# A change to a kernel

A Trainium2 kernel in raw Bass. Each change is traced through the code before it is run; then its result is given, and at the end why.

## The inputs

From the reference program:

~~~python
D_MODEL = 1024
BATCH = 1
SEQ = 256
DEPTH = 2
N_MIXERS = 2
N_REC_LAYERS = (DEPTH + 1) // 2
N_ATT_LAYERS = DEPTH // 2
EPS = 1e-6
D_RNN = D_MODEL
RG_BLOCKS = 4
RG_BW = D_RNN // RG_BLOCKS
CONV_W = 4
RG_C = 8.0
H_ATT = 16
D_QK = 64
D_V = 64
D_LAT = 128
H_IDX = 8
D_IDX = 64
TOPK_MAX = 256
Q_BLOCK = 128
ATT_SCALE = D_QK ** -0.5
IDX_W_SCALE = (H_IDX ** -0.5) * (D_IDX ** -0.5)
ATT_IN_SPLITS = [H_ATT * D_QK,
                 H_ATT * D_QK + D_LAT,
                 H_ATT * D_QK + D_LAT + H_IDX * D_IDX,
                 H_ATT * D_QK + D_LAT + H_IDX * D_IDX + D_IDX]
ATT_IN_DIM = ATT_IN_SPLITS[-1] + H_IDX
NUM_BUCKETS = 32
MAX_DISTANCE = 128
MAX_EXACT = NUM_BUCKETS // 2
D_FF = 4 * D_MODEL
DEPTH_2 = 1
GRID_W = 64
CTX_LEN = 256
D_BRANCH = D_MODEL // 2
NA_HEAD_DIM = 64
NA_HEADS = D_BRANCH // NA_HEAD_DIM
WIN_ROWS = 8
WIN_COLS = 16
Q_COLS = 16
BAND_COLS = min(Q_COLS + WIN_COLS, GRID_W)
SHORT_CONV_W = 3
CONF_CONV_W = 31
N_BRANCH = 3
NEG_INF = -1e30
def setup_inputs(seed=0):
    out = dict(first_inputs(seed))
    for name, value in second_inputs(seed + 1).items():
        if name != "x":
            out[name + "_2"] = value
    return out
def setup_inputs(seed=0):
    import zlib
    import numpy as np
    out = dict(_drawn_inputs(seed))
    spreads = {}
    factors = {'rec_b_a': 8.0,
     'rec_b_x': 8.0,
     'att_kv_norm_g': 7.488,
     'ctx_2': 2.742,
     'q_norm_g_2': 8.0,
     'k_norm_g_2': 8.0,
     'rpb_2': 52.912,
     'conv_conf_b_2': 8.0,
     'ln_conf_g_2': 5.851,
     'ln_conf_b_2': 25.811}
    for name, (base, spread) in spreads.items():
        noise = np.random.default_rng([zlib.crc32(name.encode()), seed]).standard_normal(out[name].shape)
        drawn = base * np.exp(spread * noise) if base else spread * noise
        out[name] = __import__('jax').numpy.asarray(drawn.astype(out[name].dtype))
    for name, factor in factors.items():
        out[name] = (out[name] * factor).astype(out[name].dtype)
    return out
~~~

## The kernel

This version passes the check below. Parts that the changes do not touch are left out, as marked.

~~~python
import math
import numpy as np
import concourse.bass as bass
from concourse import mybir
ACT = mybir.ActivationFunctionType
ALU = mybir.AluOpType
AX = mybir.AxisListType
F32 = mybir.dt.float32
F32R = mybir.dt.float32r
EPS = 1e-6
NEG = -1e30
NRAW = 5
# ... lines 13 to 24 left out
CON_COLS = (("ident", 128), ("causal", 384), ("window", 64),
# ... lines 26 to 28 left out
    at, n = {}, 0
    for name, c in cols:
        at[name] = (n, n + c)
# ... lines 32 to 45 left out
        self.tiles, self.freed, self.owner, self.of, self.i = tiles, [()] * len(tiles), [None] * len(tiles), {}, -1
# ... lines 47 to 60 left out
):
    S = {name: nc.alloc_semaphore("s_" + name) for name in (
        "vec con ri0 ri1 ri2 ri3 x0 x1 x2 x3 raw0 raw1 raw2 raw3 raw4 table cond e w aw0 aw1 bt ctx nb out "
        "mm wh wl negh pad xg sq sqa var rst rs xh xl x rate ratex xr xc tap sg th ig gl a sqr v u ii hs gelu "
        "y yh yl eb silu hr hh hsq hl dn ada cnd qi ki wt rq wi c csq cvar crs ch cl rt sc sel mk kk vv q bm lg "
        "ex pt rc os oh ol cm hch hcl fsq fa fv fpow frs qg hsqr hv hp hy qkh qkl m2 vx zero nbw pre ca tg up "
        "sa scz cgt cv by bb bz byz ybh ybl cf lsum lc lsq lacc lnv lnr rsl ly lt lq ych ycl "
# ... lines 68 to 104 left out
    NEGH = place("negh", [128, 32])
    TINY = place("tiny", [128, 64])
# ... lines 107 to 114 left out
    VAR, RST = TINY[:, 0:2], TINY[:, 2:4]
# ... lines 116 to 125 left out
    ident = cc("ident")
    PSUM = [nc.alloc_psum_tensor(f"ps{i}", [128, 512], F32) for i in range(6)]
    PAIR = nc.alloc_psum_tensor("ps67", [128, 1024], F32)
    MAIN = [Bank(p) for p in PSUM[0:4]]
    AUX = [Bank(p) for p in PSUM[4:6] + [PAIR[:, 0:512], PAIR[:, 512:1024]]]
    chunks, split, whole, at, ends = [], [], {}, {}, {}
# ... lines 132 to 175 left out
        pair([f"gate{2 * j}", f"gate{2 * j + 1}"], rec_w_in, 0, j * 256)
    for j in range(4):
        pair([f"ro{2 * j}", f"ro{2 * j + 1}"], rec_w_out, 0, j * 256)
    plan_mlp(0)
    ATT = len(chunks)
    plan_att()
    MLP1 = len(chunks)
    plan_mlp(1)
    BLOCK2 = len(chunks)
    for name, base in (("k2", 512), ("v2", 1024)):
        for j in range(2):
            rows(name, j, w_in2, base)
    for name, t in CS[::2]:
        pair([f"{name}{t}", f"{name}{t + 1}"], w_in2, 0, BASE[name] + t * 128)
    for j in range(2):
        rows("q2", j, w_in2, 0)
    for name, t in ZS[::2]:
        pair([f"{name}{t}", f"{name}{t + 1}"], w_in2, 0, BASE[name] + t * 128)
    for i, w in ((1, w_out_b), (0, w_out_a), (2, w_out_c)):
        for j in range(4):
            pair([f"m{i}.{2 * j}", f"m{i}.{2 * j + 1}"], w_in2, 0, 5632 + i * 1024 + j * 256)
            c = chunk(4, w[:, j * 256:(j + 1) * 256].rearrange("(k p) c -> p k c", p=128), 1024)
            cut(f"out{i}.{j}", c, lambda raw: raw[:, 0:1024].rearrange("p (k c) -> p k c", k=4))
    for j in range(4):
        pair([f"fo{2 * j}", f"fo{2 * j + 1}"], w_o2, 0, j * 256)
    def raw_of(i):
        c, view = split[i]
        return view(RAW[c % NRAW])
    def parts_of(i):
        shape = raw_of(i).shape
        return [w[i % NW][:, 0:shape[1] * shape[2]].rearrange("p (k c) -> p k c", k=shape[1]) for w in (WH, WL)]
    def ahead(name, lag=0):
        i = at[name]
        h = min(AHEAD_H - lag, 1 + i // 2)
        return i + h + 1, i + min(AHEAD_L - lag, h) + 1
    made = {"h": 0, "l": 0}
    def highs(e, q, upto):
        while made["h"] < min(upto, len(split)):
            i = made["h"]
            c = split[i][0]
            q.wait_ge(S[f"raw{c % NRAW}"], 16 * (c // NRAW + 1))
            if i >= NW:
                q.wait_ge(S["mm"], released[i - NW])
            e.activation(parts_of(i)[0], raw_of(i), ACT.Copy).then_inc(S["wh"], 1)
            made["h"] += 1
    def lows(e, q, upto):
        while made["l"] < min(upto, len(split)):
            i = made["l"]
            q.wait_ge(S["wh"], i + 1)
            e.tensor_tensor(parts_of(i)[1], raw_of(i), f32(parts_of(i)[0]), op=ALU.subtract).then_inc(S["wl"], 1)
            made["l"] += 1
    done, ps, released, turns = {}, {}, {}, {"mm": 0, "main": 0}
    def closing(name, o=None):
        turns["mm"] += 1
        done[name], ps[name] = turns["mm"], o
        return S["mm"]
    def claim(q, bank, *freed):
        for sem, value in bank.freed:
            q.wait_ge(sem, value)
        bank.freed = freed
        return bank.t
    def main(q, *freed):
        turns["main"] += 1
        return claim(q, MAIN[(turns["main"] - 1) % 4], *freed)
    def free(q, freed):
        for sem, value in freed:
            q.wait_ge(sem, done[value] if isinstance(value, str) else value)
    def product(e, q, name, o, xh, xl, th, tl, ks=range(8), first=0, start=True, stop=True, release=True):
        i = at[name]
        H, L = parts_of(i)
        for n, k in enumerate(ks):
            q.wait_ge(S["wh"], i + 1)
            q.wait_ge(*th(k))
            e.matmul(o, H[:, first + n], xh[:, k], start=start and n == 0, stop=False)
            q.wait_ge(*tl(k))
            e.matmul(o, H[:, first + n], xl[:, k], start=False, stop=False)
            q.wait_ge(S["wl"], i + 1)
            ins = e.matmul(o, L[:, first + n], xh[:, k], start=False, stop=stop and n == len(ks) - 1)
        if release:
            ins.then_inc(closing(name, o), 1)
# ... lines 256 to 261 stand in the diff
        q.wait_ge(S["con"], 16)
        e.matmul(p[:, 0:2], SQA[:, 0:128], cc("i1024"), start=True, stop=True)
        e.matmul(p[:, 2:4], SQA[:, 128:256], cc("i1024"), start=True, stop=True).then_inc(closing(f"sum{r}", p), 1)
# ... lines 265 to 273 stand in the diff
                q.wait_ge(S["mm"], done[f"sum{r - 1}"])
            e.activation(SQA[:], src, ACT.Square).then_inc(S["sq"], 1)
            return
        if t > 2:
            q.wait_ge(S["sqa"], 7 * r + t - 2)
        e.activation(SQB[t % 2][:], src, ACT.Square).then_inc(S["sq"], 1)
    def rms_add(e, q, r, t):
        if t:
            q.wait_ge(S["sq"], 8 * r + t + 1)
            if t > 1:
                q.wait_ge(S["sqa"], 7 * r + t - 1)
            e.tensor_tensor(SQA[:], SQA[:], SQB[t % 2][:], op=ALU.add).then_inc(S["sqa"], 1)
    def rms_variance(e, q, r):
        q.wait_ge(S["mm"], done[f"sum{r}"])
        if r:
            q.wait_ge(S["rst"], r)
        e.tensor_scalar(VAR, ps[f"sum{r}"][:, 0:4:2], EPS, None, op0=ALU.add).then_inc(S["var"], 1)
    def rms_power(e, q, r):
        q.wait_ge(S["var"], r + 1)
        if r:
            q.wait_ge(S["mm"], done[f"spread{r - 1}"])
        if r == 3:
            q.wait_ge(S["rq"], 1)
        e.tensor_tensor(RST, VAR, NEGH[:, 0:2], op=ALU.pow).then_inc(S["rst"], 1)
    def x_add(e, q, r, t, src):
        q.wait_ge(S["xl"], 8 * r + t + 1)
        e.tensor_tensor(X[:, t], X[:, t], src, op=ALU.add).then_inc(S["x"], 1)
    def x_low(e, q, r, t, gain):
        q.wait_ge(S["xh"], 8 * r + t + 1)
        e.scalar_tensor_tensor(XL[:, t], X[:, t], gain, f32(XH[:, t]), op0=ALU.mult, op1=ALU.subtract).then_inc(
            S["xl"], 1)
    def x_high(e, q, r, t, gain, free_of):
        q.wait_ge(S["x"], 8 * (r - 1) + t + 1)
        q.wait_ge(S["mm"], done[free_of])
        e.activation(XH[:, t], X[:, t], ACT.Copy, scale=gain).then_inc(S["xh"], 1)
    TM = Slots(TMP)
    for t in range(8):
        TM.take(f"v{t}")
        TM.drop(f"v{t}", (S["v"], t + 1))
    for l in range(2):
        for f in range(32):
            TM.take(f"r{l}.{f}")
            TM.take(f"s{l}.{f}")
            TM.drop(f"r{l}.{f}", (S["hsq"], 32 * l + f + 1))
            TM.drop(f"s{l}.{f}", (S["hl"], 32 * l + f + 1))
            if l and 18 <= f < 26:
                TM.take(f"c{f - 18}")
                TM.drop(f"c{f - 18}", (S["hcl"], f - 17))
        for t in range(8):
            TM.take(f"m{l}.{t}")
            if l and t:
                for i in range(2):
                    TM.take(f"f{t}.{i}")
                    TM.drop(f"f{t}.{i}", (S["fa"], 2 * (t - 1) + i + 1))
            TM.drop(f"m{l}.{t}", (S["x"], 8 * (1 + 2 * l) + t + 1))
    RIW = place("riw", [128, 4, 2, 2, 256], at=[HALF])
    at_r = [ARENA]
    XRP = place("xrp", [128, 8, 260], at=at_r)
    XC = place("xc", [128, 8, 256], at=at_r)
    align(at_r)
    YH = place("yh", [128, 8, 256], F32R, at=at_r)
    YL = place("yl", [128, 8, 256], F32R, at=at_r)
    GL = place("gl", [128, 8, 256], at=at_r)
    RR = place("rr", [128, 8, 256], at=at_r)
    II = place("ii", [128, 8, 256], at=at_r)
    XG = place("xg", [128, 8, 256], at=at_r)
    TH = XRP[:, :, 0:256]
    Z = [SMALL[:, 8 * i:8 * i + 8] for i in range(11)]
    lam, cneg, cpos = vc("lam", 0, 8), Z[9], Z[10]
    def tensor_whole(e, q, name, o, between=None):
        c, view = whole[name]
        w = view(RAW[c % NRAW])
        q.wait_ge(S[f"raw{c % NRAW}"], 16 * (c // NRAW + 1))
        for k in range(8):
            if k == 4 and between:
                between(e, q, 0)
            q.wait_ge(S["xg"], k + 1)
            ins = e.matmul(o, w[:, k], XG[:, k], start=k == 0, stop=k == 7)
        ins.then_inc(closing(name, o), 1)
    def tensor_x(e, q, name, freed, between=None):
# ... lines 354 to 358 left out
    def tensor_block(e, q, n):
        q.wait_ge(S[f"ri{n}"], 32)
        for t in (2 * n, 2 * n + 1):
            for m in range(2):
                o = claim(q, (AUX[2], AUX[3], AUX[0], AUX[1])[2 * (t % 2) + m], (S["sg"], 2 * t + m + 1))[:, 0:256]
# ... lines 364 to 367 left out
                ins.then_inc(closing(f"ri{t}.{m}", o), 1)
    def tensor_mixer(e, q):
        q.wait_ge(S["negh"], 1)
        for _ in range(WARM):
            e.matmul(AUX[3].t[:, 0:128], NEGH[:, 0:1].to_broadcast([128, 128]), NEGH[:, 0:1].to_broadcast([128, 128]),
# ... lines 373 to 582 left out
        scalar_decay(e, q, 0)
        for t in range(1, 8):
            scalar_decay(e, q, t)
            scalar_decay_square(e, q, t - 1)
        scalar_decay_square(e, q, 7)
        for t in range(8):
            q.wait_ge(S["v"], t + 1)
            e.activation(TH[:, t], TH[:, t], ACT.Sqrt).then_inc(S["u"], 1)
        for t in range(4):
            scalar_gelu(e, q, t)
        for t in range(4):
            scalar_y_high(e, q, t)
        for n in (4, 6):
            for t in (n, n + 1):
                scalar_gelu(e, q, t)
            for t in (n, n + 1):
                scalar_y_high(e, q, t)
    at_h = [HALF]
    CB = place("cb", [128, 2, 1024], at=at_h)
    at_aw = at_h[0]
    EB = place("eb", [16, 384], at=at_h)
    RB = place("rb", [32, 16], at=at_h)
    BUCKET = place("bucket", [32, 384], at=at_h)
    at_h = [at_aw]
    AW = [place(f"aw{i}", [128, 1024], at=at_h) for i in range(2)]
    e_dram = nc.dram_tensor("e_scratch", (16, 384), F32, kind="Internal").ap()
    w_dram = nc.dram_tensor("w_scratch", (120, 64, 64), F32, kind="Internal").ap()
    ADA_STEPS = [(n, src) for n in range(24) for src in ((1, 0) if n < 16 else (0,))]
    JUNK = 31
    def lag(f, last):
        return 1 if f == last else 0
    def tensor_ro(e, q):
        for f in range(8):
            o = main(q, (S["x"], f + 1))[:, 0:256]
            product(e, q, f"ro{f}", o, YH, YL, lambda k: (S["yh"], k + 1), lambda k: (S["yl"], k + 1))
        p = claim(q, AUX[2], (S["eb"], 1))
        q.wait_ge(S["table"], 32)
        e.matmul(p[0:16, 0:384], RB[:], BUCKET[:], start=True, stop=True).then_inc(closing("eb", p[0:16, 0:384]), 1)
    def vector_ro(e, q):
        for f in range(8):
            lows(e, q, ahead(f"ro{f}", lag(f, 7))[1])
            q.wait_ge(S["mm"], done[f"ro{f}"])
            x_add(e, q, 0, f, ps[f"ro{f}"])
            x_low(e, q, 1, f, vc("mlp0", f))
            rms_add(e, q, 1, f)
    def scalar_ro(e, q):
        for f in range(8):
            highs(e, q, ahead(f"ro{f}", lag(f, 7))[0])
            x_high(e, q, 1, f, vc("mlp0", f), "gate7")
            rms_square(e, q, 1, f, X[:, f])
        q.wait_ge(S["mm"], done["eb"])
        e.activation(EB[:], backwards(ps["eb"]), ACT.Copy).then_inc(S["eb"], 1)
        q.wait_ge(S["cond"], 16)
        e.activation(CB[:], CB[:], ACT.Silu).then_inc(S["silu"], 1)
    at_h = [ARENA]
    HH = [place("hh0", [128, 32, 256], F32R, at=at_h)]
    HL = [place("hl0", [128, 32, 256], F32R, at=at_h)]
    at_h = [ARENA]
    HH.append(place("hh1", [128, 32, 256], F32R, at=at_h))
    HL.append(place("hl1", [128, 32, 256], F32R, at=at_h))
    HCH = place("hch", [128, 8, 256], F32R, at=[HALF])
    HCL = place("hcl", [128, 8, 256], F32R, at=[HALF + 8192])
    CTX = place("ctx", [128, 8, 256], at=[HALF + 8192])
    def tensor_up(e, q, l, f):
        o = main(q, (S["hr"], 32 * l + f + 1))[:, 0:256]
        product(e, q, f"up{l}.{f}", o, XH, XL, *of_x(1 + 2 * l))
    def tensor_down(e, q, l, j):
        o = {}
        for k in range(4):
            for i in range(2):
                f = 2 * j + i
                if k == 0:
                    o[i] = main(q, (S["dn"], 8 * l + f + 1))[:, 0:256]
                product(e, q, f"dn{l}.{f}.{k}", o[i], HH[l], HL[l],
                        lambda n: (S["hh"], 32 * l + n + 1), lambda n: (S["hl"], 32 * l + n + 1),
                        ks=range(8 * k, 8 * k + 8), start=k == 0, stop=k == 3)
    def tensor_mlp(e, q, l):
        for f in range(32):
            tensor_up(e, q, l, f)
            if f == 0:
                rms_sum_pe(e, q, 1 + 2 * l)
            if f == 1:
                rms_spread_pe(e, q, 1 + 2 * l)
            if l and f == 15:
                rms_sum_pe(e, q, 4)
            if l and f == 16:
                rms_spread_pe(e, q, 4)
        for j in range(4):
            tensor_down(e, q, l, j)
        if l == 0:
            AUX[2].freed = AUX[3].freed = ((S["ada"], JUNK),)
    def scalar_up(e, q, l, f):
        highs(e, q, ahead(f"up{l}.{f}", lag(f, 0))[0])
        if f == 1:
            q.wait_ge(S["mm"], done[f"spread{1 + 2 * l}"])
            if l == 0:
                q.wait_ge(S["gl"], 8)
            else:
                q.wait_ge(S["q"], 8)
            e.activation(RS[:], ps[f"spread{1 + 2 * l}"][:, 0:256], ACT.Square).then_inc(S["rs"], 1)
        r, freed = TM.of[f"r{l}.{f}"]
        q.wait_ge(S["mm"], done[f"up{l}.{f}"])
        free(q, freed)
        e.activation(r[:], ps[f"up{l}.{f}"], ACT.Relu).then_inc(S["hr"], 1)
        q.wait_ge(S["hr"], 32 * l + f + 1)
        e.activation(HH[l][:, f], r[:], ACT.Square).then_inc(S["hh"], 1)
        s, freed = TM.of[f"s{l}.{f}"]
        free(q, freed)
        e.activation(s[:], r[:], ACT.Square).then_inc(S["hsq"], 1)
    def vector_up(e, q, l, f):
        lows(e, q, ahead(f"up{l}.{f}", lag(f, 0))[1])
        if f == 0:
            rms_variance(e, q, 1 + 2 * l)
        q.wait_ge(S["hsq"], 32 * l + f + 1)
        e.tensor_tensor(HL[l][:, f], TM.of[f"s{l}.{f}"][0][:], f32(HH[l][:, f]), op=ALU.subtract).then_inc(S["hl"], 1)
    def vector_down(e, q, l, f):
        q.wait_ge(S["mm"], done[f"dn{l}.{f}.3"])
        q.wait_ge(S["rs"], 2 + 2 * l)
        m, freed = TM.of[f"m{l}.{f}"]
        free(q, freed)
        e.tensor_tensor(m[:], ps[f"dn{l}.{f}.3"], RS[:], op=ALU.mult).then_inc(S["dn"], 1)
        q.wait_ge(S["dn"], 8 * l + f + 1)
        x_add(e, q, 1 + 2 * l, f, m[:])
    def vector_ada(e, q, i):
        if i >= len(ADA_STEPS):
            return
        n, src = ADA_STEPS[i]
        q.wait_ge(S[f"aw{n % 2}"], 16 * (n // 2 + 1))
        q.wait_ge(S["silu"], 1)
        if i:
            q.wait_ge(S["ada"], i)
        e.scalar_tensor_tensor(PAIR[:] if src else AW[n % 2][:], AW[n % 2][:], 1.0, CB[:, src], op0=ALU.mult,
                               op1=ALU.mult, accum_out=(ADC if src else ADA)[:, n:n + 1]).then_inc(S["ada"], 1)
    def vector_modulation(e, q):
        q.wait_ge(S["ada"], 40)
        e.tensor_tensor(ADA[:], ADA[:], vc("b_ada", 0, 24), op=ALU.add).then_inc(S["cnd"], 1)
        e.tensor_tensor(ADC[:], ADC[:], vc("b_ada", 0, 16), op=ALU.add).then_inc(S["cnd"], 1)
        q.wait_ge(S["cnd"], 2)
        e.scalar_tensor_tensor(GC[:], ADC[:, 8:16], 1.0, vc("g2", 0, 8), op0=ALU.add, op1=ALU.mult).then_inc(
            S["cnd"], 1)
        e.scalar_tensor_tensor(GX[:], ADA[:, 8:16], 1.0, vc("g2", 0, 8), op0=ALU.add, op1=ALU.mult).then_inc(
            S["cnd"], 1)
        q.wait_ge(S["cnd"], 4)
        e.tensor_tensor(GX[:], GX[:], vc("fin", 0, 8), op=ALU.mult).then_inc(S["cnd"], 1)
        e.tensor_scalar(G0[:], ADA[:, 16:24], 0.5, None, op0=ALU.mult).then_inc(S["cnd"], 1)
        e.tensor_scalar(vc("conf_w", 0, 124), vc("conf_w", 0, 124), 0.5, None, op0=ALU.mult).then_inc(S["cnd"], 1)
        e.tensor_scalar(LNH[:], vc("ln_g", 0, 8), 0.5, None, op0=ALU.mult).then_inc(S["cnd"], 1)
    def vector_mlp0(e, q):
        step = 0
        for f in range(32):
            vector_up(e, q, 0, f)
            if f > 6 and f % 4:
                vector_ada(e, q, step)
                step += 1
        for j in range(4):
            for k in range(4):
                for i in range(2):
                    f = 2 * j + i
                    lows(e, q, ahead(f"dn0.{f}.{k}")[1])
                    if k == 3:
                        vector_down(e, q, 0, f)
                        x_low(e, q, 2, f, vc("mix1", f))
                        rms_add(e, q, 2, f)
                    if 8 * j + 2 * k + i < 24:
                        vector_ada(e, q, step)
                        step += 1
        vector_modulation(e, q)
    def scalar_mlp0(e, q):
        for f in range(32):
            scalar_up(e, q, 0, f)
# ... lines 753 to 860 left out
    def tensor_score(e, q, j):
        for hh in range(2):
            n = 2 * (QI_AT[j] - 1) + hh
            sl = slice(64 * hh, 64 * hh + 64)
            p = claim(q, AUX[2 + hh], (S["rt"], n + 1))
            q.wait_ge(S["qi"], QI_AT[j])
            q.wait_ge(S["ki"], 2)
            for blk, (lo, hi) in enumerate(SPANS):
                ins = e.matmul(p[:, lo:hi], QI[sl, j, blk * 128:blk * 128 + 128], KI[sl, 0:hi - lo],
                               start=True, stop=True)
            ins.then_inc(closing(f"dot{n}", p[:, 0:384]), 1)
    def tensor_latent(e, q):
# ... lines 873 to 877 left out
        p = claim(q, AUX[2], (S["wi"], 2))
        q.wait_ge(S["wt"], 1)
        for blk in range(2):
            ins = e.matmul(p[:, 8 * blk:8 * blk + 8], WT[64:72, blk * 128:blk * 128 + 128], ident[64:72, 64:72],
                           is_transpose=True)
        ins.then_inc(closing("wi", p), 1)
        tensor_x2(e, q, "qi0", (S["qi"], 2))
        p = claim(q, AUX[0], (S["cvar"], 1))
        q.wait_ge(S["csq"], 1)
        for blk in range(2):
            ins = e.matmul(p[:, 2 * blk:2 * blk + 2], CSQ[:, blk * 128:blk * 128 + 128], cc("i128"),
                           start=True, stop=True)
        ins.then_inc(closing("csum", p), 1)
        tensor_score(e, q, 3)
        tensor_x2(e, q, "qi1", (S["qi"], 3))
        p = claim(q, AUX[1], (S["c"], 2))
        q.wait_ge(S["crs"], 1)
        for blk in range(2):
            ins = e.matmul(p[:, blk * 128:blk * 128 + 128], CRS[:, blk:blk + 1].to_broadcast([128, 128]), ident,
                           start=True, stop=True)
        ins.then_inc(closing("cspread", p), 1)
# ... lines 899 to 903 left out
        for m in range(8):
# ... lines 905 to 911 left out
            e.matmul(o, L[:, m], CH[:], start=False, stop=True).then_inc(closing(f"kk{m}", o), 1)
# ... lines 913 to 917 left out
        for blk in range(2):
            sl = slice(blk * 128, blk * 128 + 128)
            for half in range(2):
                ks = slice(4 * half, 4 * half + 4)
                p = main(q, (S["vv"], 2 * blk + half + 1))
                q.wait_ge(S["wh"], i + 1)
                e.matmul(p[:], CH[:, sl], H[:, ks], start=True, stop=False)
                e.matmul(p[:], CL[:, sl], H[:, ks], start=False, stop=False)
                q.wait_ge(S["wl"], i + 1)
                e.matmul(p[:], CH[:, sl], L[:, ks], start=False, stop=True).then_inc(
                    closing(f"vv{2 * blk + half}", p[:]), 1)
# ... lines 929 to 935 left out
    def tensor_logits(e, q, h):
        m, sl = h // 2, slice(64 * (h % 2), 64 * (h % 2) + 64)
        p = claim(q, AUX[h % 2], (S["lg"], 2 * h + 2))
        q.wait_ge(S["q"], m + 1)
        q.wait_ge(S["kk"], m + 1)
        for blk, (lo, hi) in enumerate(SPANS):
            ins = e.matmul(p[:, lo:hi], Q[sl, m, blk * 128:blk * 128 + 128], KK[sl, m, 0:hi - lo],
                           start=True, stop=True)
        ins.then_inc(closing(f"lg{h}", p), 1)
    def tensor_flip(e, q, h):
        p = claim(q, AUX[2 + h % 2], (S["pt"], h + 1))
        q.wait_ge(S["ex"], 2 * h + 2)
        for i in range(3):
            ins = e.matmul(p[:, i * 128:(i + 1) * 128], SX[h % 3][:, i * 128:(i + 1) * 128], ident, is_transpose=True)
        ins.then_inc(closing(f"flip{h}", p[:, 0:384]), 1)
    def tensor_values(e, q, h):
        cols, pt = slice(64 * h, 64 * h + 64), PT[h % 2]
# ... lines 953 to 957 left out
        e.matmul(p[:, 64:128], pt[:, 256:384], VV[:, 1, cols], start=False, stop=True).then_inc(
            closing(f"val{h}", p[:, 0:128]), 1)
    def tensor_outputs(e, q, m):
        p = main(q, (S["ol"], m + 1))
        q.wait_ge(S["os"], 2 * m + 2)
        for blk in range(2):
            ins = e.matmul(p[:, blk * 128:blk * 128 + 128], OS[m % 2][:, blk], ident, is_transpose=True)
        ins.then_inc(closing(f"heads{m}", p[:, 0:256]), 1)
# ... lines 966 to 997 left out
        for blk, (lo, hi) in enumerate(SPANS):
# ... lines 999 to 1003 left out
        for blk, (lo, hi) in enumerate(SPANS):
            q.wait_ge(S["sel"], 4 * n + 1 + blk)
            e.match_replace(SC[:, lo:hi], M8[blk], SC[:, lo:hi], -3e38).then_inc(S["sel"], 1)
    def vector_latent(e, q):
# ... lines 1008 to 1016 left out
        e.scalar_tensor_tensor(RQ, RST, 8 ** -0.5 * 64 ** -0.5, RST, op0=ALU.mult, op1=ALU.mult).then_inc(S["rq"], 1)
        q.wait_ge(S["rq"], 1)
        q.wait_ge(S["mm"], done["wi"])
        for blk in range(2):
# ... lines 1021 to 1047 left out
        for blk, (lo, hi) in enumerate(SPANS):
# ... lines 1049 to 1054 left out
    def vector_values(e, q, h):
# ... lines 1056 to 1062 left out
        e.tensor_tensor(OS[h // 2 % 2][:, :, 64 * (h % 2):64 * (h % 2) + 64],
                        ps[f"val{h}"].rearrange("p (a d) -> p a d", a=2),
                        rc.unsqueeze(2).to_broadcast([128, 2, 64]), op=ALU.mult).then_inc(S["os"], 1)
# ... lines 1066 to 1153 left out
        for blk, (lo, hi) in enumerate(SPANS):
# ... lines 1155 to 1222 left out
    LV, LR = TINY[:, 24:26], TINY[:, 26:28]
# ... lines 1224 to 1308 left out
    def tensor_final_sum(e, q):
        p = claim(q, AUX[0], (S["fv"], 2))
# ... lines 1311 to 1315 left out
        ins.then_inc(closing("fsum", p), 1)
    def tensor_final_spread(e, q):
        p = claim(q, AUX[1], (S["frs"], 2))
        q.wait_ge(S["fpow"], 1)
        for b in range(4):
            ins = e.matmul(p[:, b * 128:(b + 1) * 128], FR[:, b:b + 1].to_broadcast([128, 128]), ident,
                           start=True, stop=True)
        ins.then_inc(closing("fspread", p), 1)
    def tensor_rows(e, q, name, tiles, parts, blk, *freed):
        xh, xl, th, tl = parts
        o = main(q, *freed)[:, 0:256]
        sl = slice(blk * 128, blk * 128 + 128)
        for k in range(8):
# ... lines 1329 to 1332 left out
            e.matmul(o, xh[:, k, sl], H[:, k % 4], start=k == 0, stop=False)
            q.wait_ge(*tl(k))
            e.matmul(o, xl[:, k, sl], H[:, k % 4], start=False, stop=False)
            q.wait_ge(S["wl"], i + 1)
            ins = e.matmul(o, xh[:, k, sl], L[:, k % 4], start=False, stop=k == 7)
        ins.then_inc(closing(name, o), 1)
# ... lines 1339 to 1342 left out
    def tensor_turn(e, q, n):
        p = claim(q, AUX[2 + n % 2], (S["qkl"], n + 1))
        q.wait_ge(S["hy"], 2 * n + 2)
        for m in range(2):
            for blk in range(2):
                lo = (2 * m + blk) * 128
                ins = e.matmul(p[:, lo:lo + 128], T2.of[f"y{2 * n + blk}"][0][:, m * 128:m * 128 + 128], ident,
                               is_transpose=True)
        ins.then_inc(closing(f"turn{n}", p), 1)
    def tensor_values2(e, q, n):
        j, context = V_ORDER[n]
        for blk in range(2):
# ... lines 1355 to 1360 left out
    def tensor_logits2(e, q, i):
        h, blk = i // 2, i % 2
        m, sl = h // 2, slice(64 * (h % 2), 64 * (h % 2) + 64)
        p = claim(q, AUX[i % 2], (S["lg2"], i + 1))
        qh, ql = (x[sl, m, blk * 128:blk * 128 + 128] for x in (QH, QL))
        q.wait_ge(S["qkl"], 5 + m // 2)
        for j, (kh, kl) in enumerate(((KH, KL), (KCH, KCL))):
            o = p[:, 256 * j:256 * j + 256]
            e.matmul(o, qh, kh[sl, m], start=True, stop=False)
            e.matmul(o, ql, kh[sl, m], start=False, stop=False)
            ins = e.matmul(o, qh, kl[sl, m], start=False, stop=True)
        ins.then_inc(closing(f"lgs{i}", p), 1)
    def tensor_flip2(e, q, i):
        p = claim(q, AUX[2], (S["pt2"], i + 1))
        q.wait_ge(S["ex2"], i + 1)
        for j in range(4):
            ins = e.matmul(p[:, j * 128:(j + 1) * 128], SL[i % 3][:, j * 128:(j + 1) * 128], ident, is_transpose=True)
        ins.then_inc(closing(f"flips{i}", p), 1)
    def tensor_weighted2(e, q, i):
        cols = slice(64 * (i // 2), 64 * (i // 2) + 64)
        p = claim(q, AUX[3], (S["os2"], i + 1))
        q.wait_ge(S["pt2"], i + 1)
        q.wait_ge(S["vx"], 8)
        for j in range(4):
            ins = e.matmul(p[:, 0:64], PT2[i % 2][:, j * 128:(j + 1) * 128], (VL, VX)[j // 2][:, j % 2, cols],
                           start=j == 0, stop=j == 3)
        ins.then_inc(closing(f"vals{i}", p[:, 0:64]), 1)
    def tensor_outputs2(e, q, m):
        p = main(q, (S["yam"], m + 1))
        q.wait_ge(S["os2"], 4 * m + 4)
        for blk in range(2):
            ins = e.matmul(p[:, blk * 128:blk * 128 + 128], OS2[m % 2][:, blk], ident, is_transpose=True)
        ins.then_inc(closing(f"headss{m}", p[:, 0:256]), 1)
    def tensor_attend(e, q, k):
        if 0 <= k - 2 < 16:
            tensor_flip2(e, q, k - 2)
        if k < 16:
            tensor_logits2(e, q, k)
        if 0 <= k - 3 < 16:
            tensor_weighted2(e, q, k - 3)
        if k >= 7 and (k - 7) % 4 == 0:
            tensor_outputs2(e, q, (k - 7) // 4)
    def tensor_branch(e, q, b):
        i = BRANCHES[b]
        yh, yl, th, tl = ((YAH, YAL, "yah", "yal"), (YBH, YBL, "ybh", "ybl"), (YCH, YCL, "ych", "ycl"))[i]
        for j in range(4):
            for f in (2 * j, 2 * j + 1):
                tensor_x4(e, q, f"m{i}.{f}", (S["gt"], 8 * b + f + 1))
            for f in (2 * j, 2 * j + 1):
                o = main(q, (S["mg"], 8 * b + f + 1))[:, 0:256]
                t = at[f"out{i}.{j}"]
                H, L = parts_of(t)
                wk = slice(128 * (f % 2), 128 * (f % 2) + 128)
                for k in range(4):
                    q.wait_ge(S["wh"], t + 1)
                    q.wait_ge(S[th], k + 1)
                    e.matmul(o, H[:, k, wk], yh[:, k], start=k == 0, stop=False)
                    q.wait_ge(S[tl], k + 1)
                    e.matmul(o, H[:, k, wk], yl[:, k], start=False, stop=False)
                    q.wait_ge(S["wl"], t + 1)
                    ins = e.matmul(o, L[:, k, wk], yh[:, k], start=False, stop=k == 3)
                ins.then_inc(closing(f"out{i}.{f}", o), 1)
                if f % 2:
                    released[t] = done[f"out{i}.{f}"]
                if b == 1:
                    tensor_layer_norm(e, q, f)
    def tensor_layer_norm(e, q, f):
        if f == 1:
            p = claim(q, AUX[0], (S["lc"], 4))
            q.wait_ge(S["lsum"], 3)
            e.matmul(p[:, 0:256], cc("i512")[:, 0:1].to_broadcast([128, 128]), T2.of["ln"][0][:],
                     start=True, stop=True).then_inc(closing("lnm", p[:, 0:256]), 1)
        if f == 2:
            p = claim(q, AUX[1], (S["lnv"], 1))
            q.wait_ge(S["lacc"], 3)
            for blk in range(2):
                ins = e.matmul(p[:, 2 * blk:2 * blk + 2], T2.of["ln"][0][:, blk * 128:blk * 128 + 128], cc("i512"),
                               start=True, stop=True)
            ins.then_inc(closing("lnv", p), 1)
        if f == 3:
# ... lines 1441 to 1448 stand in the diff
        tensor_head(e, q, 1, "k2.0.0", CTX_ROWS, False)
        tensor_final_sum(e, q)
        tensor_head(e, q, 2, "k2.1.0", CTX_ROWS, False)
        tensor_final_spread(e, q)
        tensor_head(e, q, 3, "k2.1.0", CTX_ROWS, False)
        tensor_turn(e, q, 0)
        tensor_values2(e, q, 0)
        tensor_turn(e, q, 1)
        for n in range(4, 8):
            tensor_head(e, q, n, f"k2.{n // 2 - 2}.0", X_ROWS, True)
# ... lines 1459 to 1464 stand in the diff
            tensor_x4(e, q, f"{name}{t}", (S["ca"], t + 1) if name == "ca" else (S["up"], t + 1))
        for n in range(8, 12):
            tensor_head(e, q, n, f"q2.{n // 2 - 4}.0", X_ROWS, True)
        z_out = {"az": "sa", "cz": "scz", "bc": "cgt", "bv": "cv", "bb": "bb", "bz": "bz"}
        for i, (name, t) in enumerate(ZS):
            tensor_x4(e, q, f"{name}{t}", (S[z_out[name]], t + 1))
            if 1 <= i < 3:
                tensor_turn(e, q, 3 + i)
            if i >= 4:
                tensor_attend(e, q, i - 4)
        for b in range(3):
            tensor_branch(e, q, b)
        for f in range(8):
            o = main(q, (S["fx"], f + 1))[:, 0:256]
            product(e, q, f"fo{f}", o, MH, ML, lambda k: (S["mh"], k + 1), lambda k: (S["ml"], k + 1))
    def vector_head(e, q, n):
        v = HR[n % 4][:, 0:4]
        q.wait_ge(S["hsqr"], n + 1)
        if n > 3:
            q.wait_ge(S["hy"], n - 3)
        e.tensor_reduce(v, T2.of[f"s{n}"][0][:].rearrange("p (h d) -> p h d", h=4), AX.X, ALU.add).then_inc(
            S["hv"], 1)
        q.wait_ge(S["hv"], 2 * n + 1)
        e.tensor_scalar(v, v, EPS, None, op0=ALU.add).then_inc(S["hv"], 1)
    def vector_normed(e, q, n):
        y, freed = T2.of[f"y{n}"]
        q.wait_ge(S["hp"], n + 1)
        free(q, freed)
        e.tensor_tensor(y[:].rearrange("p (h d) -> p h d", h=4), ps[f"hn{n}"].rearrange("p (h d) -> p h d", h=4),
                        HR[n % 4][:, 4:8].unsqueeze(2).to_broadcast([128, 4, 64]), op=ALU.mult).then_inc(S["hy"], 1)
    def vector_turn(e, q, n):
        H, L, gain = NORMS[n // 2]
        H, L = (x[:, 2 * (n % 2):2 * (n % 2) + 2].rearrange("p m t -> p (m t)") for x in (H, L))
        q.wait_ge(S["qkh"], n + 1)
        if n > 3:
            q.wait_ge(S["qg"], 1)
        e.scalar_tensor_tensor(L, ps[f"turn{n}"][:, 0:512], gain, f32(H), op0=ALU.mult, op1=ALU.subtract).then_inc(
            S["qkl"], 1)
    def vector_modulated(e, q, *ts):
        for t in ts:
            m, freed = T2.of[f"md{t}"]
            q.wait_ge(S["frs"], 1)
            q.wait_ge(S["x"], 24 + t + 1)
            free(q, freed)
            e.scalar_tensor_tensor(m[:], X[:, t], GX[:, t:t + 1], SQX[:], op0=ALU.mult, op1=ALU.mult).then_inc(
                S["m2"], 1)
            if t:
                vector_modulated_low(e, q, t - 1)
            if t == 7:
                vector_modulated_low(e, q, 7)
    def vector_modulated_low(e, q, t):
        q.wait_ge(S["xh"], 32 + t + 1)
        e.scalar_tensor_tensor(XL[:, t], T2.of[f"md{t}"][0][:], ADA[:, t:t + 1], f32(XH[:, t]), op0=ALU.add,
                               op1=ALU.subtract).then_inc(S["xl"], 1)
    def vector_prenorm(e, q, *ts):
        for t in ts:
            q.wait_ge(S["frs"], 2)
            q.wait_ge(S["xl"], 32 + t + 1)
            e.scalar_tensor_tensor(X[:, t], X[:, t], vc("fin", t), RS[:], op0=ALU.mult, op1=ALU.mult).then_inc(
                S["pre"], 1)
    def vector_window(e, q, h):
        nb = NB[:, h * 384:(h + 1) * 384].rearrange("p (u c) -> p u c", u=6)
        q.wait_ge(S["nb"], 256)
        e.scalar_tensor_tensor(nb, nb, -1.0, cc("window").unsqueeze(1).to_broadcast([128, 6, 64]), op0=ALU.mult,
                               op1=ALU.add).then_inc(S["nbw"], 1)
    TAPS = [(t, j) for pr in (0, 2) for j in range(31) for t in (pr, pr + 1)]
    conv = {"n": 0, "up": 0, "at": {}}
    def vector_convolve(e, q, n):
        for _ in range(min(n, len(TAPS) - conv["n"])):
            t, j = TAPS[conv["n"]]
            if t >= conv["up"]:
                return
            conv["n"] += 1
            w = vc("conf_w", 4 * j + t)
            if j == 0:
                q.wait_ge(S["up"], t + 1)
                e.tensor_scalar(CA[:, t], UP[:, t, 0:256], w, vc("conf_b", t), op0=ALU.mult, op1=ALU.add).then_inc(
                    S["cf"], 1)
            else:
                q.wait_ge(S["cf"], conv["at"][t])
# ... lines 1545 to 1597 left out
        h, blk = i // 2, i % 2
# ... lines 1599 to 1915 left out
    def gpsimd_block2(e, q):
        def power(n):
            q.wait_ge(S["hv"], 2 * n + 2)
            e.tensor_tensor(HR[n % 4][:, 4:8], HR[n % 4][:, 0:4], NEGH[:, 0:4], op=ALU.pow).then_inc(S["hp"], 1)
# ... lines 1920 to 1922 left out
        e.tensor_tensor(FR, FV, NEGH[:, 0:4], op=ALU.pow).then_inc(S["fpow"], 1)
# ... lines 1924 to 1933 left out
        e.tensor_tensor(LR, LV, NEGH[:, 0:2], op=ALU.pow).then_inc(S["lnr"], 1)
    def sync_chunk(e, q, c):
        nk, src, n = chunks[c]
        before = c - NRAW
# ... lines 1938 to 2012 left out
    with nc.Block() as block:
# ... lines 2014 to 2041 left out
        def _(e):
            q = Lane(e)
            e.memset(NEGH[:], -0.5).then_inc(S["negh"], 1)
# ... lines 2045 to 2048 left out
            e.tensor_tensor(CRS, CVAR, NEGH[:, 0:2], op=ALU.pow).then_inc(S["crs"], 1)
# ... lines 2050 to 2061 left out
def constants():
# ... lines 2063 to 2067 left out
    put("ident", np.eye(128))
# ... lines 2069 to 2121 left out
~~~

## The check

Each version is built for the chip and then run in the instruction-level simulator with its race detector on. The run must end, and the outputs must be finite and agree with the reference within bounds. A version can fail by a data race, a semaphore race, a deadlock, NaN or inf, wrong values, a read of memory that it has not written, or a refusal by the build. The simulator fills memory that was never written with NaN and refuses most reads of bytes that still belong to an earlier tile. The race detector takes semaphore waits and drains, with what follows from them, as order. Queue order serves between TensorE's matmuls and transposes, except in the row-tile case below; on another engine it does not order a compute instruction's write after an earlier compute instruction's read, whatever the distance. It also counts as data races, when nothing orders them, two engines on one PSUM bank and 32-partition quadrant, reads included; two matmuls from different row tiles of one tiling mode into one bank and quadrant; and two Pool instructions in which different Q7 cores both read or both write the same 16 partitions, the cores being counted from each operand's start partition. A wait on an engine's compute instruction covers its earlier compute instructions. Most reads of SBUF or PSUM bytes last written under another tensor's name are refused, padding included.

## Change 1, to the kernel above

~~~diff
--- before.py
+++ after.py
@@ -256,6 +256,13 @@
             released[i] = done[name]
     def of_x(r):
         return lambda k: (S["xh"], 8 * r + k + 1), lambda k: (S["xl"], 8 * r + k + 1)
+    def spread(e, o, row):
+        for sl in (slice(0, 64), slice(64, 128)):
+            ins = e.matmul(o[:, sl], row[sl].to_broadcast([64, 128]), ident[sl, sl], start=True, stop=True)
+        return ins
+    def half_rows(e, bank):
+        e.matmul(bank[:, 0:256], NEGH[0:64, 0:1].to_broadcast([64, 128]), NEGH[0:64, 0:1].to_broadcast([64, 256]),
+                 start=True, stop=True)
     def rms_sum_pe(e, q, r):
         p = claim(q, AUX[0], (S["var"], r + 1))
         q.wait_ge(S["sqa"], 7 * (r + 1))
@@ -265,9 +272,8 @@
     def rms_spread_pe(e, q, r):
         p = claim(q, AUX[1], (S["rs"], r + 1))
         q.wait_ge(S["rst"], r + 1)
-        e.matmul(p[:, 0:128], RST[:, 0:1].to_broadcast([128, 128]), ident, start=True, stop=True)
-        e.matmul(p[:, 128:256], RST[:, 1:2].to_broadcast([128, 128]), ident, start=True, stop=True).then_inc(
-            closing(f"spread{r}", p), 1)
+        spread(e, p[:, 0:128], RST[:, 0:1])
+        spread(e, p[:, 128:256], RST[:, 1:2]).then_inc(closing(f"spread{r}", p), 1)
     def rms_square(e, q, r, t, src):
         if t == 0:
             if r:
@@ -1441,8 +1447,7 @@
             p = claim(q, AUX[0], (S["rsl"], 1))
             q.wait_ge(S["lnr"], 1)
             for blk in range(2):
-                ins = e.matmul(p[:, blk * 128:blk * 128 + 128], LR[:, blk:blk + 1].to_broadcast([128, 128]), ident,
-                               start=True, stop=True)
+                ins = spread(e, p[:, blk * 128:blk * 128 + 128], LR[:, blk:blk + 1])
             ins.then_inc(closing("lns", p[:, 0:256]), 1)
     def tensor_block2(e, q):
         tensor_head(e, q, 0, "k2.0.0", CTX_ROWS, False)
@@ -1459,6 +1464,7 @@
         tensor_turn(e, q, 2)
         tensor_values2(e, q, 1)
         tensor_turn(e, q, 3)
+        half_rows(e, claim(q, AUX[0]))
         tensor_values2(e, q, 2)
         tensor_values2(e, q, 3)
         for name, t in CS:
~~~

### Trace

**Step 1. The hunks in order.**
- Hunk 1 adds `spread(e, o, row)`: two matmuls per call, K = 64 each, on SBUF partitions 0 to 63 and then 64 to 127, into `o[:, 0:64]` and `o[:, 64:128]`. It also adds `half_rows(e, bank)`: one K = 64 matmul from `NEGH` into columns 0 to 255 of a bank.
- Hunk 2 is in `rms_spread_pe`: two K = 128 matmuls become four K = 64 ones in `AUX[1]` (`PSUM[5]`), with the closing increment of `spread{r}` on the last.
- Hunk 3 is in `tensor_layer_norm` at f == 3: the same replacement in `AUX[0]` (`PSUM[4]`), with `LR` as source and `lns` closing.
- Hunk 4 is in `tensor_block2`: `half_rows(e, claim(q, AUX[0]))` goes between `tensor_turn(e, q, 3)` and `tensor_values2(e, q, 2)`. It has no semaphore of its own.

**Step 2. Shapes and operand legality of `spread`.** With `row = RST[:, 0:1]`, `row[sl]` is [64, 1] and `to_broadcast([64, 128])` is the stationary operand, K = 64 and M = 128. `ident[sl, sl]` is [64, 64], the moving operand. The output is `o[:, sl]`, [128, 64]. K agrees on both sides and both operands start at the same partition, 0 or 64, which are legal row tile starts. All operands are fp32. Passing code already slices this way: `QI[sl, j, ...]` with `sl` from 64, and `ident[64:72, 64:72]`. Nothing here is refused by a rule that is visible.

**Step 3. Values of `spread`.** The output at (m, n) of the first matmul is the sum over k in 0..63 of row[k]·I[k, n], which is row[n]. The second gives row[64 + n] at column 64 + n. The old K = 128 product gave row[n] for n in 0..127, so the two halves together give the same 128 columns. The arithmetic is right when the matmuls land undisturbed.

**Step 4. Accumulate bits.** Each matmul has `start=True`, which clears the bits of the whole bank over all four quadrants but not the data. No later matmul in the group accumulates, so clearing bits of columns 0 to 63 by the second matmul costs nothing. The partial results stay.

**Step 5. Which row tile does each matmul use, and into what bank?** Does the split put two row tiles into one bank? First trip, r = 0: `p = claim(q, AUX[1], (S["rs"], 1))`, wait `rst` ≥ 1, then:
- matmul 1: rows 0 to 63, row tile 0 of the 64-row mode, PSUM[5] columns 0 to 63, partitions 0 to 127;
- matmul 2: rows 64 to 127, row tile 64 of the same mode, PSUM[5] columns 64 to 127, partitions 0 to 127;
- matmul 3: row tile 0, columns 128 to 191;
- matmul 4: row tile 64, columns 192 to 255, with the increment of `mm`.

Every pair of neighbours is on different row tiles of one mode, and all four write the same bank in all four quadrants. Disjoint columns are no help: the Trainium skill's PSUM page says that different row tiles may not access one bank at the same time, that software must synchronise them, and that two such writes in one bank × quadrant raised the collision error from four fp32 columns per matmul. Here each has 64.

**Step 6. Is there an order between matmul 1 and matmul 2?** The body of `spread` is the loop with `ins = e.matmul(...)` and nothing else. There is no `wait_ge`, no `then_inc` on the first, and no drain. The one increment is on the fourth matmul, after all of them. The TensorE queue is the only order, and the check takes queue order between TensorE's matmuls and transposes except across row tiles of one tiling mode in one bank and quadrant. The Trainium skill's TensorE page describes matmuls on different row groups as starting about 4 ns apart and running together. The pair is therefore unordered. This happens on every schedule, since issue order is fixed and adjacent.

**Step 7. Does the passing kernel show such a pair is tolerated?** In `tensor_score`, hh = 0 and hh = 1 use rows 0 to 63 and 64 to 127, but in `AUX[2 + hh]`, two separate banks. `tensor_logits` uses `AUX[h % 2]`, so an even h (rows 0 to 63) stays in `AUX[0]` and an odd h in `AUX[1]`. In `tensor_logits2`, i = 1 (rows 0 to 63) and i = 3 (rows 64 to 127) share `AUX[1]`, but the claim at i = 3 waits `lg2` ≥ 2, a reader of the i = 1 result. None of these is an unguarded pair, so they give no cover for step 6.

**Step 8. Later trips.** r = 1 in `tensor_mlp` at f == 1 repeats the pattern in `AUX[1]`, as do r = 3 there and r = 4 at f == 16. In `tensor_layer_norm` at f == 3, blk 0 gives row tiles 0 and 64 in columns 0 to 127 of `AUX[0]`, and blk 1 gives them in columns 128 to 255. That is the same fault in another bank.

**Step 9. Readers of the spread results.** RS is made after `q.wait_ge(S["mm"], done[f"spread{...}"])`. The increment sits on the last matmul, and a wait on an engine's compute instruction covers its earlier compute instructions. The reader is ordered after all four, so no second fault arises here. The `mm` count per call is still one.

**Step 10. `half_rows`.** The operands are [64, 128] and [64, 256] broadcasts of `NEGH`, filled by `e.memset(NEGH[:], -0.5)` and waited for in `tensor_mixer` through `negh` ≥ 1. The output has 256 columns, within a bank. `claim(q, AUX[0])` performs the waits of the previous user and sets `freed` to `()`. That previous reader is complete before this write. The next claimant gets no waits, yet no printed line reads this result, and its writes come from TensorE. Whether the next user of `AUX[0]` meets it as another row tile depends on left-out lines. Among printed users, `tensor_logits2` with i = 0 is row tile 0 as well, which queue order serves. No fault can be shown here.

**Step 11. Weighing.** The certain fault is the unsynchronised pair of row tiles in one bank and quadrant within `spread`, first reached in the r = 0 call of `rms_spread_pe`, ahead of the other sites. Values, shapes, semaphore counts and readers close. The forecast is a data race reported between the first two matmuls of `spread`.

Verdict before the run: it fails with a data race (chance of passing: 4 in 100).

### Result

The version failed with a data race.

~~~text
PsumBankConflict: PSUM bank conflict (core 0): PE WRITE(ps5) and the earlier PE WRITE(ps5) both use PSUM bank 5, partitions 0-31, and nothing orders them: the earlier instruction is PE instruction #34 and engine PE is only synchronized with PE instructions through #25. PSUM collision: two Tensor Engine matmuls from different row tiles (stationary operands at SBUF partitions 0 and 64, tiling mode 64x128) write the same PSUM bank quadrant (partitions 0-127 and 0-127) without ordering. The PE array runs different row tiles of one tiling mode concurrently; on trn2 this is NRT error 1004 (PSUM_COLLISION) at 4 or more fp32 columns per matmul and silently wrong sums at 1-2 columns.
Prior Instruction I-217 :  PE Matmult wait:S[s_rst]>=1 out=[dt.float32@ps5_set:[[512, 128], [1, 64]]] in=[dt.float32@sb_con_49_set:[[582, 64], [1, 64]], dt.float32@tiny_81_set+2:[[64, 64], [0, 128]]] start_tensor_calc=True stop_tensor_calc=True tile_size=(64, 128) tile_position=(0, 0) 
Current Instruction I-218 :  PE Matmult out=[dt.float32@ps5_set+64:[[512, 128], [1, 64]]] in=[dt.float32@sb_con_49_set+37312:[[582, 64], [1, 64]], dt.float32@tiny_81_set+4098:[[64, 64], [0, 128]]] start_tensor_calc=True stop_tensor_calc=True tile_size=(64, 128) tile_position=(64, 0) 
~~~

## Trying a fix

Steps 5 and 6 found this fault. PE instructions I-217 and I-218 are the first two matmuls of `spread`, at `tile_position` (0, 0) and (64, 0), both in `ps5`. Nothing orders them; instruction #34 is synchronized only through #25. A completion wait can separate the two row tiles here, also in the `lns` spread.

~~~diff
--- before.py
+++ after.py
@@ -257,7 +257,12 @@
     def of_x(r):
         return lambda k: (S["xh"], 8 * r + k + 1), lambda k: (S["xl"], 8 * r + k + 1)
-    def spread(e, o, row):
+    def spread(e, q, o, row):
         for sl in (slice(0, 64), slice(64, 128)):
-            ins = e.matmul(o[:, sl], row[sl].to_broadcast([64, 128]), ident[sl, sl], start=True, stop=True)
+            if sl.start:
+                ins.then_inc(closing("half"), 1)
+                q.wait_ge(S["mm"], done["half"])
+            for b in range(2):
+                ins = e.matmul(o[:, 128 * b + sl.start:128 * b + sl.stop], row[sl, b:b + 1].to_broadcast([64, 128]),
+                               ident[sl, sl], start=True, stop=True)
         return ins
     def half_rows(e, bank):
@@ -273,6 +278,5 @@
         p = claim(q, AUX[1], (S["rs"], r + 1))
         q.wait_ge(S["rst"], r + 1)
-        spread(e, p[:, 0:128], RST[:, 0:1])
-        spread(e, p[:, 128:256], RST[:, 1:2]).then_inc(closing(f"spread{r}", p), 1)
+        spread(e, q, p, RST).then_inc(closing(f"spread{r}", p), 1)
     def rms_square(e, q, r, t, src):
         if t == 0:
@@ -1447,7 +1451,5 @@
             p = claim(q, AUX[0], (S["rsl"], 1))
             q.wait_ge(S["lnr"], 1)
-            for blk in range(2):
-                ins = spread(e, p[:, blk * 128:blk * 128 + 128], LR[:, blk:blk + 1])
-            ins.then_inc(closing("lns", p[:, 0:256]), 1)
+            spread(e, q, p, LR).then_inc(closing("lns", p[:, 0:256]), 1)
     def tensor_block2(e, q):
         tensor_head(e, q, 0, "k2.0.0", CTX_ROWS, False)
~~~

Both low halves now run on row tile 0, then TensorE waits for their completion through `mm`, then both high halves run on row tile 64. One wait separates the only change of row tile in each bank, and the next claim waits for a reader. `closing` counts the added increment, so later `done` values move with it. The risks are a left-out line that assumes a fixed `mm` count, and a left-out user of `AUX[0]` after `half_rows`. Both seem small. Chance of passing: 87 in 100.

The patched version passed the check.

The run confirms that one completion wait between the row tiles clears the report; the patched version was not run on a chip. It cures the fault and gives up the overlap of low and high halves. The `LR` hunk was not tested alone. "#34 is synchronized only through #25" misreads the message: #34 is the earlier matmul, and PE is synchronized through #25. "The only change of row tile in each bank" holds within one `spread` call only: `tensor_logits2` uses both row tiles in `AUX[1]`.

## Why change 1 failed

The deciding rule is in the message and in the Trainium skill's PSUM page: different row tiles may not write one bank at the same time, and software must order them. Before the change each of these matmuls used all 128 rows, so no two row tiles met here.

A chip would meet this fault too. The page reports error 1004 for such pairs from four fp32 columns per matmul, and these have 64. This kernel itself was not run on a chip.

The trace in hindsight. Steps 5 and 6 decide the case and hold. The `s_rst` ≥ 1 wait confirms step 11's claim that the r = 0 call is met first. The failing run did not reach the `LR` site of step 8; the patched version orders it in the same way. Step 9's count of one `mm` increment per call holds for the failing version; the patched `spread` adds a second, which `closing` counts. Step 10 left the next user of `AUX[0]` open. The patched version keeps the `half_rows` call at the same place and passed, so the check finds no fault there.

To carry over. When a matmul is split along its contraction into slices that run on different row tiles of one tiling mode, check whether the parts write the same PSUM bank and quadrant. If they do, queue order is not enough and disjoint columns do not help.
